# A change to a kernel

A Trainium2 kernel in Tile. Each change is traced through the code before it is run; then its result is given, and at the end why.

## The inputs

From the reference program:

~~~python
D_MODEL = 1024
BATCH = 1
SEQ = 256
DEPTH = 2
N_MIXERS = 2
EPS = 1e-6
BLOCK = 128
RET_HEADS = D_MODEL // 256
RET_DK = 256
RET_DV = 2 * RET_DK
RET_QK = RET_HEADS * RET_DK
RET_V = RET_HEADS * RET_DV
RET_IN = 2 * RET_QK + 2 * RET_V
ROPE_BASE = 10000.0
SB_HEADS = D_MODEL // 64
SB_DH = 64
SB_IN = 3 * SB_HEADS * SB_DH
D_FF = 2816
CONV_W = 3
DEPTH_2 = 1
D_MIX = D_MODEL
D_MLSTM = D_MIX // 2
D_MOBA = D_MIX - D_MLSTM
MLSTM_HEADS = 4
MLSTM_HEAD_DIM = D_MLSTM // MLSTM_HEADS
MLSTM_CHUNK = 64
CONV_WIDTH = 4
MOBA_HEADS = 8
MOBA_HEAD_DIM = D_MOBA // MOBA_HEADS
MOBA_BLOCK = 256
MOBA_TOPK = 3
MOBA_Q_CHUNK = 32
N_GROUPS = 4
EXPERTS_PER_GROUP = 8
N_EXPERTS = N_GROUPS * EXPERTS_PER_GROUP
EXPERT_TOPK = 2
D_EXPERT = 512
MOE_ROW_BLOCK = 256
IN_COLS = 4 * D_MLSTM + 2 * MLSTM_HEADS + 3 * D_MOBA
_drawn_inputs = setup_inputs
def setup_inputs(seed=0):
    out = dict(first_inputs(seed))
    for name, value in second_inputs(seed + 1).items():
        if name != "x":
            out[name + "_2"] = value
    return out
def setup_inputs(seed=0):
    import zlib
    import numpy as np
    out = dict(_drawn_inputs(seed))
    spreads = {}
    factors = {'sb_norm': 3.939,
     'b_ada_2': 3.206,
     'g_norm1_2': 8.0,
     'b_conv_2': 128.002,
     'g_mlstm_head_2': 8.0,
     'g_norm2_2': 4.693,
     'b_router_group_2': 64.0,
     'b_router_expert_2': 8.0,
     'g_final_2': 20.82}
    for name, (base, spread) in spreads.items():
        noise = np.random.default_rng([zlib.crc32(name.encode()), seed]).standard_normal(out[name].shape)
        drawn = base * np.exp(spread * noise) if base else spread * noise
        out[name] = __import__('jax').numpy.asarray(drawn.astype(out[name].dtype))
    for name, factor in factors.items():
        out[name] = (out[name] * factor).astype(out[name].dtype)
    return out
~~~

## The kernel

This version passes the check below. Parts that the changes do not touch are left out, as marked.

~~~python
import collections
import functools
from contextlib import ExitStack
import numpy as np
import concourse.bass as bass
import concourse.tile as tile
from concourse import mybir
F32 = mybir.dt.float32
F32R = mybir.dt.float32r
BF16 = mybir.dt.bfloat16
I32 = mybir.dt.int32
U32 = mybir.dt.uint32
# ... lines 13 to 15 left out
T = 256
NT = 2
D = 1024
KC = 8
EPS = 1e-6
RH = 4
FB = 22
E = 32
SL = 64
# ... lines 25 to 32 stand in the diff
        "exp": "exp_and_others"}
class Half:
    def __init__(self, st, i):
        self.st, self.i, self.q = st, i, {}
    def __getitem__(self, c):
# ... lines 38 to 41 left out
class Stream:
    def __init__(self, nc, ring, split, plan):
        self.nc, self.split, self.plan = nc, split, plan
        self.slots = [(ring, "ring", RING)] * RING
        self.at = 0
        self.nd = self.ns = self.ng = self.cur = 0
        self.raw, self.parts, self.free = {}, {}, RING
        self.done, self.tail, self.hold = set(), 0, False
        self.todo = collections.deque()
        self.quarters = [(c, h) for c, (_, _, s) in enumerate(plan) if s for h in range(4)]
        self.dve = set()
    def extend(self, pool, tag, n):
        k = (self.nd - self.at) % len(self.slots)
        self.slots = [(pool, tag, n)] * n + self.slots[k:] + self.slots[:k]
# ... lines 56 to 66 stand in the diff
            self.raw[self.nd] = t
            self.nd += 1
            self.free -= 1
    def release(self, c):
        self.raw.pop(c)
# ... lines 72 to 76 left out
    def ahead(self, n):
        while self.ns < len(self.quarters) and self.ns <= n:
# ... lines 79 to 81 left out
            src = self.raw[c][:, h * 512:h * 512 + 512]
            hi = self.split.tile([128, 512], F32R, tag="hi", name="hi", bufs=NSPLIT)
            lo = self.split.tile([128, 512], F32R, tag="lo", name="lo", bufs=NSPLIT)
# ... lines 85 to 109 left out
    def chunk(self, name):
# ... lines 111 to 113 left out
        assert self.plan[c][0] == name, (name, self.plan[c][0])
        self.cur += 1
        return c, self.raw[c]
class Body:
    COLS = {"big": 2048, "mid": 1024, "rot": 512, "row": 768, "nat": 1024, "gain": 1024, "k2": 512, "k1": 256,
            "kr": 388, "kz": 768}
    F32RS = {"big", "mid", "rot", "row"}
# ... lines 121 to 127 stand in the diff
        self.psa = None
        ctx.enter_context(tc.manual_schedule())
        self.banks("psa")
        ctx.callback(lambda: self.psa_ctx.__exit__(None, None, None))
        self.phase_ctx = None
# ... lines 133 to 140 stand in the diff
        def add(name, arr, idx=None, split=True):
            for i in (range(arr.shape[0]) if idx is None else idx):
                plan.append((name, arr[i], split))
        def ada(s, name, arr, n=8):
            add("ada", a["ada"][s], range(8 - n, 6), split=False)
            add(name, arr, [0])
            add("ada", a["ada"][s], range(6, 8), split=False)
# ... lines 148 to 186 left out
    def declare(self, pool, **bufs):
        for cls, n in bufs.items():
            self.bufs[cls] = (pool, n)
    def phase(self, name, **bufs):
        self.end_phase()
        self.phase_ctx = self.tc.tile_pool(name=name, bufs=1, side="left")
# ... lines 193 to 198 left out
    def view(self, cls, shape, name):
        pool, bufs = self.bufs[cls]
        t = pool.tile([128, self.COLS[cls]], F32R if cls in self.F32RS else F32, tag=cls, name=name, bufs=bufs)
        t = t[:, 0:int(np.prod(shape[1:]))]
        return t if len(shape) == 2 else t.rearrange("p (a b) -> p a b", a=shape[1])
    def pair(self, shape, cls, name):
        return [self.view(cls, shape, name + s) for s in "hl"]
    def small(self, name, n=2):
        return self.const.tile([128, n], F32, tag=f"sm{n}", name=name, bufs=16)
    def junk(self, n):
        return self.const.tile([128, 512], BF16, tag="junk", name="junk", bufs=1)[:, 0:n]
    def w(self, name="w"):
        return self.ps.tile([128, 512], F32, tag="w", name=name, bufs=4)
# ... lines 212 to 220 left out
    def load(self, name, shape, src, eng=None, pool=None):
        t = (pool or self.const).tile(shape, F32, name=name)
        (eng or self.nc.gpsimd).dma_start(out=t, in_=src)
        return t
    def gain(self, src):
        t = self.view("gain", [128, D], "gain")
        self.nc.gpsimd.dma_start(out=t, in_=src.partition_broadcast(128))
        return [t[:, 0:512], t[:, 512:]]
    def table(self, name):
        self.set = name
        self.nc.scalar.preload_act_table_set(SETS[name])
    def mm3(self, out, l, r, start, stop, **k):
        mm = self.nc.tensor.matmul
        mm(out, l[0], r[0], start=start, stop=False, **k)
        mm(out, l[0], r[1], start=False, stop=False, **k)
        mm(out, l[1], r[0], start=False, stop=stop, **k)
    def hilo(self, hi, lo, src):
        self.nc.scalar.activation(hi, src, AF.Copy)
        self.nc.vector.tensor_tensor(lo, src, hi.bitcast(F32), op=ALU.subtract)
    def transpose4(self, src, c0, name="tr", p=None):
        p = self.w(name) if p is None else p
        for j in range(4):
            self.nc.tensor.transpose(p[:, j * 128:j * 128 + 128], src[:, c0 + j * 128:c0 + j * 128 + 128], self.ident)
        return p
    def natural(self, name, xT, evac, mid=None):
        out = [self.w("nat_ps") for _ in range(NT)]
        for g in range(4):
# ... lines 248 to 250 left out
            for t in range(NT):
                for k in range(2):
                    kc = g * 2 + k
# ... lines 254 to 257 left out
    def transposed(self, name, xT, outs, split=False):
        if split:
            hs = [self.st.half(name) for _ in outs]
# ... lines 261 to 271 left out
    def rows(self, name, yT, accs, first, last, gate=None):
# ... lines 273 to 282 left out
        st = self.st
        hs = [st.half(name) for _ in yT]
        st.hold = True
        for i, hh in enumerate(hs):
            for h in range(2):
                part(0, i, h, hh)
        self.table(self.norm_set)
        for h in range(2):
            self.add_x(0, h, accs[0][h], gate)
            self.nh(0, h)
# ... lines 293 to 299 stand in the diff
                self.nb(0)
        self.na(1)
        st.hold = False
    def add_x(self, t, h, s, gate=None):
        nc = self.nc
        c = slice(h * 512, h * 512 + 512)
        if gate is not None:
            g = self.view("k2", [128, 512], "gx")
            nc.vector.tensor_tensor(g, s, gate[:, c], op=ALU.mult)
            s = g
        nc.vector.tensor_tensor(self.x[:, t, c], self.x[:, t, c], s, op=ALU.add)
        self.square(t, h)
    def square(self, t, h):
        if h == 0:
# ... lines 314 to 322 stand in the diff
            nc.vector.tensor_tensor(r[:, 0:1], ss[:, 0:1], ss[:, 1:2], op=ALU.add)
            return self.rsqrt(r[:, 0:1], D)
        nc.vector.tensor_scalar(r[:, 0:1], ss[:, 0:1], 1.0 / D, EPS, op0=ALU.mult, op1=ALU.add)
        if self.set == "ln":
            nc.scalar.activation(r[:, 1:2], ss[:, 1:2], AF.Ln, scale=1.0 / D, bias=r[:, 0:1])
# ... lines 328 to 334 stand in the diff
        c = s.shape[-1]
        h, y, u = [self.small(x)[:, 0:c] for x in "hyu"]
        V.tensor_scalar(h, s, 0.5 / n, 0.5 * EPS, op0=ALU.mult, op1=ALU.add)
        yi = y.bitcast(I32)
        V.tensor_scalar(yi, h.bitcast(I32), -0.5, float(0x5F3759DF - 0x00400000), op0=ALU.mult, op1=ALU.add)
        for _ in range(3):
            if eng is None:
# ... lines 342 to 360 left out
    def norm_b(self, t, y, xT):
        ps = [self.transpose4(y, h * 512, p=self.a("tr")) for h in range(2)]
# ... lines 363 to 365 left out
    def xT(self):
        return self.pair([128, KC, T], "big", "xT")
    def plain_norm(self):
        self.norm_set = "sqrt"
        y = {}
        def na(t):
            y[t] = self.norm_a(t, self.gain_next)
        def nb(t):
# ... lines 374 to 380 stand in the diff
        self.gate = more() if more else None
        self.st.ahead(self.st.ng + 1)
        self.nb(1)
        self.st.ahead(self.st.ng + 3)
        for _ in range(3):
            next(fill)
        self.fill = fill
        return self.nxT
    def filled(self):
        for _ in self.fill:
            pass
    def ada(self, s):
        nc = self.nc
        p = self.w("ada")
        for kc in range(KC):
            c, raw = self.st.chunk("ada")
            for g in range(4):
                nc.tensor.matmul(p[32 * g:32 * g + 32, 0:384], self.csil[:, kc:kc + 1].to_broadcast([128, 32]), raw[:, g * 384:g * 384 + 384],
                                 start=kc == 0, stop=kc == KC - 1)
            self.st.release(c)
            yield
        if s % 2:
            m = self.mod[:, s // 2, :]
        else:
            m = self.view("nat", [128, 384], "mod")
            nc.gpsimd.dma_start(out=m, in_=self.arr["bada"][:, s, :])
        nc.vector.tensor_tensor(m, m, p[:, 0:384], op=ALU.add)
        yield
        q = self.w("adaT")
        for j in range(3):
# ... lines 411 to 419 stand in the diff
            o = 0
            for g, lo, hi in parts:
                nc.tensor.matmul(r[:, o:o + hi - lo], self.sel[:, g, :], m[:, lo:hi], start=True, stop=True)
                o += hi - lo
            nc.scalar.activation(t[:, i * 512:i * 512 + 512], r, AF.Copy)
        return t
    def setup(self):
        nc, a = self.nc, self.arr
        V = nc.vector
# ... lines 429 to 436 left out
        zero, one = self.view("nat", [128, D], "zero"), self.const.tile([1, 128], F32, name="one")
# ... lines 438 to 442 left out
        self.gain_next = [self.a("gain") for _ in range(2)]
        for h in range(2):
            nc.tensor.matmul(self.gain_next[h], one, row[0:1, h * 512:h * 512 + 512], start=True, stop=True)
        self.ss = {}
# ... lines 447 to 460 left out
        for _ in range(n):
# ... lines 462 to 467 left out
        self.gain_next = self.gain(a["ffn_norm"][0])
# ... lines 469 to 478 left out
    def rotary(self, p):
        nc = self.nc
        src = p.rearrange("p (c t) -> p c t", c=2)
# ... lines 482 to 485 left out
        nc.vector.tensor_tensor(a, src, cos, op=ALU.mult)
        nc.vector.tensor_tensor(b, src, sin, op=ALU.mult)
# ... lines 488 to 596 left out
    def stick(self, xT):
# ... lines 598 to 603 left out
        mm = functools.partial(nc.tensor.matmul, skip_group_check=True)
        C3 = lambda t: t.rearrange("p (e c) -> p e c", e=2)
        st = {}
# ... lines 607 to 659 left out
        def av(p, o=None):
            o = self.w("av") if o is None else o
            aT, v = st.pop(("a", p)), st.pop(("v", p))
            for e in range(2):
                A = [z[:, e * 384:e * 384 + 384] for z in aT]
# ... lines 665 to 697 left out
    def affine(self, out, p, h, A, B):
        for j in range(4):
            k = h * 4 + j
            i = p[:, j * 128:j * 128 + 128]
            if h:
                self.nc.scalar.activation(out[:, j, :], i, AF.Identity, scale=A[:, k:k + 1], bias=B[:, k:k + 1])
            else:
                self.nc.vector.tensor_scalar(out[:, j, :], i, A[:, k:k + 1], B[:, k:k + 1], op0=ALU.mult, op1=ALU.add)
    def affine_T(self, t, z, A, B, xT):
        nc = self.nc
        ps = [self.transpose4(z, h * 512, p=self.a("tr")) for h in range(2)]
# ... lines 709 to 713 left out
    def entry_norm(self):
        nc = self.nc
        self.norm_set = "sqrt"
        A = self.const.tile([128, KC], F32, name="A1")
        nc.vector.scalar_tensor_tensor(A, self.modc[:, 8:16], 1.0, self.gcol[:, 0, :], op0=ALU.add, op1=ALU.mult)
        B = self.modc[:, 0:8]
        zs, xs, rs, ss = {}, {}, {}, {}
        def nh(t, h):
# ... lines 722 to 727 left out
        def na(t):
# ... lines 729 to 734 left out
            for h in range(2):
                c = slice(h * 512, h * 512 + 512)
                nc.vector.tensor_scalar(z[:, c], xs[t][:, c], rr[:, 0:1], None, op0=ALU.mult)
        def nb(t):
            if t == 0:
                self.nxT = self.xT()
            self.affine_T(t, zs[t], A, B, self.nxT)
# ... lines 742 to 748 stand in the diff
        cml = self.load("cml", [128, 1414], a["cml"], pool=pp)
        ghead = self.load("ghead", [128, 512], a["ghead"].partition_broadcast(128), pool=pp)
        self.mixc = cml, ghead, wf
    def mixers(self, xT):
        nc, a = self.nc, self.arr
        mm = nc.tensor.matmul
# ... lines 755 to 757 left out
        M2, ones = cml[:, 1158:1286], cml[:, 1286:1414]
        wg = [pp.tile([128, KC, 8], F32R, name="wg" + x) for x in "hl"]
        self.hilo(wg[0], wg[1], wf)
        small, st = self.small, self.st
        gi = pp.tile([128, NT, 8], F32, name="gi")
        lf = pp.tile([128, NT, 4], F32, name="lf")
        S = {}
# ... lines 765 to 800 left out
        def qkm_post(h):
            u, s = S.pop(("u", h)), {}
            def silu():
# ... lines 804 to 933 left out
        def mo2(i, late=False):
            for e in range(2):
                sm, su = need("p", i, e)
# ... lines 937 to 964 left out
        def nat(name, evac):
# ... lines 966 to 1015 left out
        mo3(3)
        yt(2)
        yt(3)
        self.open_experts()
# ... lines 1020 to 1034 stand in the diff
        V = nc.vector
        self.norm_set = "sqrt"
# ... lines 1037 to 1126 stand in the diff
        V.tensor_copy(inc, nb)
# ... lines 1128 to 1156 stand in the diff
        for k in range(2):
            for t in range(NT):
                b = self.mp.tile([128, 128], F32, tag="bc", name="bc", bufs=2)
                nc.vector.tensor_copy(b, src[:, t, k:k + 1].to_broadcast([128, 128]))
# ... lines 1161 to 1187 stand in the diff
        p = self.w("gu")
        for kc in range(KC):
            raw, done = chunks(kc)
            for i in range(2):
# ... lines 1192 to 1208 stand in the diff
        nc = self.nc
        p = self.w("y")
        for c in range(4):
            raw, done = chunks(c)
            for i in range(2):
                h = i ^ odd
                nc.tensor.matmul(p[64 * i:64 * i + 64, :], hT[:, c, :], raw[:, h * 512:h * 512 + 512],
                                 start=c == 0, stop=c == 3)
            done()
        return p
    def scatter_rows(self, idx, rows, wts, name):
# ... lines 1220 to 1270 stand in the diff
                    now[0] = st.chunk(name)
                    return now[0][1][:, 0:D], lambda: None
                i, raw = now[0]
# ... lines 1274 to 1320 stand in the diff
                self.add_x(t, h, accs[t][h], gate2)
# ... lines 1322 to 1328 stand in the diff
        nc, a = self.nc, self.arr
        xT = self.setup()
        self.table("silu")
        fill = self.ada(0)
        self.retention(xT, fill)
        if self.upto == 1:
            return self.dump()
        xT = self.boundary(fill, 4)
        self.table("silu")
        self.gain_next = self.gain(a["sb_norm"][0])
# ... lines 1339 to 1343 left out
        xT = self.boundary(self.ada(1))
        self.table("ln")
        self.gain_next = self.gain(a["ffn_norm"][1])
# ... lines 1347 to 1350 left out
        self.conv = self.load("conv", [128, 2 * FB, 4], a["conv"][:, 1], pool=self.pp)
        xT = self.boundary(self.ada(2))
        self.table("silu")
        self.gain_next = self.gain(a["final_norm"])
        self.entry_norm()
        self.ffn(1, xT)
        if self.upto == 4:
# ... lines 1358 to 1364 stand in the diff
            return self.dump()
        self.experts()
    def dump(self):
        self.end_phase()
        self.nc.sync.dma_start(out=self.arr["out"].rearrange("(t p) d -> p t d", p=128), in_=self.x)
# ... lines 1370 to 1373 left out
def _lay(inputs):
# ... lines 1375 to 1429 left out
    o["gcol"] = c(np.stack([g("g_norm1_2")[0], g("g_norm2_2")[0]]).reshape(2, 8, 128).transpose(2, 0, 1))
    o["g_final"] = c(g("g_final_2"))
    o["gu"] = np.stack([g("w_expert_gate_2")[0].reshape(E, 4, 2, 128, 512),
                        g("w_expert_up_2")[0].reshape(E, 4, 2, 128, 512)], 3).transpose(0, 1, 4, 2, 3, 5)
    o["gu"] = c(o["gu"].reshape(E, 4, 128, 2048))
    o["dn"] = c(g("w_expert_down_2")[0].reshape(E, 2, 2, 128, 1024).transpose(0, 1, 3, 2, 4).reshape(E, 2, 128, 2048))
# ... lines 1436 to 1447 stand in the diff
        i > j, one, full, i > j, one,
        i == j, zero, none, i == j, zero,
        NEG * (i < j), zero, none, NEG * (i < j), zero,
        i <= j, full], 1).astype(f)
    o["ident"] = np.eye(128, dtype=f)
    pos = np.arange(T, dtype=np.float64)
# ... lines 1454 to 1456 left out
    lg = np.log(1.0 - 2.0 ** (-5.0 - np.arange(RH)))
# ... lines 1458 to 1461 left out
        for kt, (off, q0) in enumerate(((0, 0), (256, 128))):
# ... lines 1463 to 1480 left out
~~~

## The check

Each version is built for the chip and then run in the instruction-level simulator with its race detector on. The run must end, and the outputs must be finite and agree with the reference within bounds. A version can fail by a data race, a semaphore race, a deadlock, NaN or inf, wrong values, a read of memory that it has not written, or a refusal by the build. The simulator fills memory that was never written with NaN and refuses most reads of bytes that still belong to an earlier tile. Tile gives a tile its slot at its first write; tiles of one tag take their slots in the order in which the code first writes them, while other ready work may be reordered; a deadlock over slots is found when the kernel is built.

## Change 1, to the kernel above

~~~diff
--- before.py
+++ after.py
@@ -25,8 +25,9 @@
 XB = 7
 NEG = -1.0e30
 RING = 8
-RING2 = 1
-RING3 = 5
+RING2 = 3
+RING3 = 6
+FAR = 4096.0
 NSPLIT = 8
 AHEAD = 6
 SETS = {"sqrt": "sqrt_and_others", "silu": "silu_and_others", "ln": "natural_log_exp_and_others",
@@ -56,11 +57,19 @@
         self.at = self.nd
         self.free += n
         self.fill()
+    def buffer(self):
+        pool, tag, n = self.slots[(self.nd - self.at) % len(self.slots)]
+        return pool.tile([128, 2048], F32, tag=tag, name=tag, bufs=n)
+    def spare(self):
+        assert self.nd >= len(self.plan) and self.free > 0
+        t = self.buffer()
+        self.nd += 1
+        self.free -= 1
+        return t
     def fill(self):
         while self.nd < len(self.plan) and self.free > 0:
-            pool, tag, n = self.slots[(self.nd - self.at) % len(self.slots)]
             src = self.plan[self.nd][1]
-            t = pool.tile([128, 2048], F32, tag=tag, name=tag, bufs=n)
+            t = self.buffer()
             w = src.shape[-1] // (4 if self.nd < 2 else 1)
             for o in range(0, src.shape[-1], w):
                 self.nc.sync.dma_start(out=t[:, o:o + w], in_=src[:, o:o + w])
@@ -121,7 +130,7 @@
     def __init__(self, ctx, tc, a, upto=99):
         self.tc, self.nc, self.arr, self.ctx, self.upto = tc, tc.nc, a, ctx, upto
         pool = lambda name, **k: ctx.enter_context(tc.tile_pool(name=name, bufs=1, **k))
-        self.bufs = {}
+        self.bufs, self.route_tiles = {}, {}
         self.const = pool("const", side="left")
         ringp = pool("ringp", side="left")
         self.ps = pool("ps", space=PSUM)
@@ -133,8 +142,10 @@
         self.right = ExitStack()
         ctx.push(self.right)
         self.xp = self.right.enter_context(tc.tile_pool(name="xp", bufs=1, side="right"))
-        self.declare(self.const, nat=3, gain=1)
+        self.declare(self.const, gain=1)
         self.declare(self.xp, big=2)
+        self.natp_ctx = tc.tile_pool(name="natp", bufs=1, side="left")
+        self.declare(self.natp_ctx.__enter__(), nat=3)
         self.st = Stream(self.nc, ringp, self.xp, self.plan())
     def plan(self):
         a, plan = self.arr, []
@@ -293,7 +304,11 @@
         self.na(0)
         for h in range(2):
             for i, hh in enumerate(hs):
+                if h and i == len(hs) // 2:
+                    self.nm(0)
                 part(1, i, h, hh)
+            if h:
+                self.nl(1)
             self.add_x(1, h, accs[1][h], gate)
             self.nh(1, h)
             if not h:
@@ -314,9 +329,9 @@
             self.ss[t] = self.small("ss")
         self.nc.scalar.activation(self.junk(512), self.x[:, t, h * 512:h * 512 + 512], AF.Square,
                                   accum_out=self.ss[t][:, h:h + 1])
-    def rstd_x(self, t):
-        return self.rstd(self.ss[t])
-    def rstd(self, ss):
+    def rstd_x(self, t, out=None):
+        return self.rstd(self.ss[t], out)
+    def rstd(self, ss, out=None):
         nc = self.nc
         r = self.small("rs")
         if self.set == "exp":
@@ -328,7 +343,9 @@
             nc.scalar.activation(r[:, 1:2], r[:, 1:2], AF.Exp, scale=-0.5)
         else:
             nc.scalar.activation(r[:, 1:2], ss[:, 1:2], AF.Sqrt, scale=1.0 / D, bias=r[:, 0:1])
-            nc.vector.reciprocal(r[:, 1:2], r[:, 1:2])
+            out = r[:, 1:2] if out is None else out
+            nc.vector.reciprocal(out, r[:, 1:2])
+            return out
         return r[:, 1:2]
     def rsqrt(self, s, n, sign=False, eng=None):
         V = eng or self.nc.vector
@@ -374,7 +391,10 @@
             if t == 0:
                 self.nxT = self.xT()
             self.norm_b(t, y[t], self.nxT)
-        self.nh, self.na, self.nb = lambda t, h: None, na, nb
+        self.hooks(na, nb)
+    def hooks(self, na, nb, nh=None, nm=None, nl=None):
+        none = lambda *a: None
+        self.nh, self.na, self.nb, self.nm, self.nl = nh or none, na, nb, nm or none, nl or none
     def boundary(self, fill, n=8, more=None):
         for _ in range(n - 2):
             next(fill)
@@ -411,9 +431,8 @@
             nc.tensor.transpose(q[:, j * 128:j * 128 + 128], m[:, j * 128:j * 128 + 128], self.ident)
         nc.vector.tensor_copy(self.modc[:, s * 12:s * 12 + 12].rearrange("p (g j) -> p g j", g=4),
                               q[:, 0:384].rearrange("p (j g r) -> p g j r", j=3, r=32)[:, :, :, 0])
-    def spread(self, s, cls):
-        nc = self.nc
-        t = self.view(cls, [128, D], "gate")
+    def spread(self, s, t):
+        nc = self.nc
         m = self.mod[:, s // 2, :]
         for i, parts in enumerate((((1, 128, 384), (2, 0, 256)), ((2, 256, 384), (3, 0, 384)))):
             r = self.w("gate")
@@ -742,7 +761,7 @@
             for h in range(2):
                 c = slice(h * 512, h * 512 + 512)
                 nc.gpsimd.tensor_scalar(self.x[:, t, c], xs[t][:, c], rs[t], None, op0=ALU.mult)
-        self.nh, self.na, self.nb = nh, na, nb
+        self.hooks(na, nb, nh)
     def mix_consts(self):
         a, pp = self.arr, self.pp
         wf = self.load("wgf", [128, KC, 8], a["w_gates"], pool=pp)
@@ -1020,15 +1039,19 @@
         self.router_norm()
         self.rows("mix", [[z[:, j, :] for z in yT] for j in range(4, 8)], accs, False, True, gate=self.gate)
     def open_experts(self):
-        a = self.arr
+        nc, a = self.nc, self.arr
         self.end_phase()
+        self.natp_ctx.__exit__(None, None, None)
         mp = self.mp = self.ctx.enter_context(self.tc.tile_pool(name="mp", bufs=1, side="left"))
         self.declare(mp, k2=2)
-        tt = self.tt = {}
-        for n, shape in (("wr", [128, KC, 36]), ("br", [128, 36]), ("iota", [128, T]), ("lt", [128, 128]),
-                         ("on", [128, 128]), ("pidx", [128, 36])):
-            src = a[n].partition_broadcast(128) if n == "br" else a[n]
-            tt[n] = self.load(n, shape, src, pool=mp)
+        rc = self.load("rc", [128, 482], a["rc"], pool=mp)
+        cols, o = {}, 0
+        for n, w in (("io", 129), ("first", 32), ("past", 32), ("slot", 32), ("xslot", 1), ("lt", 128), ("on", 128)):
+            cols[n] = rc[:, o:o + w]
+            o += w
+        self.rc = cols
+        self.wr = self.load("wr", [128, KC, 36], a["wr"], pool=mp)
+        self.br = self.load("br", [128, 36], a["br"].partition_broadcast(128), pool=mp)
         self.st.extend(mp, "ring2", RING2)
     def router_norm(self):
         nc = self.nc
@@ -1037,90 +1060,123 @@
         A = self.A2 = self.mp.tile([128, KC], F32, name="A2")
         V.scalar_tensor_tensor(A, self.modc[:, 32:40], 1.0, self.gcol[:, 1, :], op0=ALU.add, op1=ALU.mult)
         B = self.B2 = self.modc[:, 24:32]
-        z = self.z = [None, None]
-        hT = [self.mp.tile([128, 4, T], F32, tag="Y", name="hx", bufs=2) for _ in range(2)]
+        p = self.w("brp")
+        for kc in range(KC):
+            nc.tensor.matmul(p[:, 0:36], B[:, kc:kc + 1].to_broadcast([128, 128]), self.wr[:, kc, :],
+                             start=kc == 0, stop=kc == KC - 1)
+        V.tensor_tensor(self.br, self.br, p[:, 0:36], op=ALU.add)
+        V.tensor_tensor(self.wr, self.wr, A[:, :, None].to_broadcast([128, KC, 36]), op=ALU.mult)
+        self.rx = self.mp.tile([128, NT], F32, name="rx")
+        hT, ps = {}, {}
         def na(t):
-            r = self.rstd_x(t)
-            z[t] = self.view("nat", [128, D], "z2")
-            for h in range(2):
-                c = slice(h * 512, h * 512 + 512)
-                V.tensor_scalar(z[t][:, c], self.x[:, t, c], r, None, op0=ALU.mult)
+            if t == 0:
+                self.rstd_x(t, self.rx[:, t:t + 1])
+        def tr(t, h, act):
+            if h == 0:
+                hT[t] = self.mp.tile([128, KC, 128], F32, tag=("Y", "xgp")[t], name="hx", bufs=1)
+            p = self.transpose4(self.x[:, t, :], h * 512, p=self.w("tr"))
+            c = slice(h * 4, h * 4 + 4)
+            p = p.rearrange("p (j t) -> p j t", j=4)
+            if act:
+                nc.scalar.activation(hT[t][:, c, :], p, AF.Copy)
+            else:
+                V.tensor_copy(hT[t][:, c, :], p)
         def nb(t):
-            if t == 0:
-                self.logits = self.w("logits")
-            ps = [self.transpose4(z[t], h * 512, p=self.w("tr")) for h in range(2)]
-            for h, p in enumerate(ps):
-                self.affine(hT[h][:, :, t * 128:t * 128 + 128], p, h, A, B)
+            tr(t, 0, True)
+            tr(t, 1, False)
+        def logits(t):
+            p = self.w("logits")
             for kc in range(KC):
-                nc.tensor.matmul(self.logits[:, t * 36:t * 36 + 36], hT[kc // 4][:, kc % 4, t * 128:t * 128 + 128],
-                                 self.tt["wr"][:, kc, :], start=kc == 0, stop=kc == KC - 1)
-        self.nh, self.na, self.nb = lambda t, h: None, na, nb
-    def route(self):
-        nc, tt = self.nc, self.tt
+                nc.tensor.matmul(p[:, 0:36], hT[t][:, kc, :], self.wr[:, kc, :], start=kc == 0, stop=kc == KC - 1)
+            return p
+        def last():
+            tr(1, 1, False)
+            self.rstd_x(1, self.rx[:, 1:2])
+            self.table("exp")
+            q = self.rank(0)
+            p = logits(1)
+            self.position(0, q)
+            self.choose(1, p)
+            self.position(1, self.rank(1))
+        self.last = last
+        self.hooks(na, nb, nm=lambda t: self.choose(t, logits(t)), nl=lambda t: tr(t, 0, True))
+    def rt(self, name, *shape, dt=F32):
+        if name not in self.route_tiles:
+            self.route_tiles[name] = self.mp.tile([128, *shape], dt, name=name)
+        return self.route_tiles[name]
+    def choose(self, t, p):
+        nc, rc = self.nc, self.rc
         V = nc.vector
-        sm = lambda name, *shape, dt=F32: self.mp.tile([128, *shape], dt, name=name)
-        mm = nc.tensor.matmul
-        p = self.logits
-        lg = p[:, 0:72].rearrange("p (t c) -> p t c", t=NT)
-        gp, eb = sm("gp", NT, 8), sm("eb", NT, 32)
-        br = lambda lo, hi: tt["br"][:, None, lo:hi].to_broadcast([128, NT, hi - lo])
-        V.memset(gp, NEG)
-        V.tensor_tensor(gp[:, :, 0:4], lg[:, :, 0:4], br(0, 4), op=ALU.add)
-        V.tensor_tensor(eb, lg[:, :, 4:36], br(4, 36), op=ALU.add)
-        gm, gx, em, ex = sm("gm", NT, 8), sm("gx", NT, 8, dt=U32), sm("em", NT, 8), sm("ex", NT, 8, dt=U32)
-        gi, ei = sm("gif", NT, 1), sm("eif", NT, 2)
-        for t in range(NT):
-            V.max(gm[:, t, :], gp[:, t, :])
-            V.max_index(gx[:, t, :], gm[:, t, :], gp[:, t, :])
-        V.tensor_copy(gi, gx[:, :, 0:1])
-        pen = sm("pen", NT, 4)
-        io = tt["iota"]
-        V.tensor_tensor(pen, io[:, None, 0:4].to_broadcast([128, NT, 4]), gi.to_broadcast([128, NT, 4]),
-                        op=ALU.is_equal)
-        V.tensor_scalar(pen, pen, 1.0, -NEG, op0=ALU.subtract, op1=ALU.mult)
-        for t in range(NT):
-            e3 = eb[:, t, :].rearrange("p (g e) -> p g e", g=4)
-            V.tensor_tensor(e3, e3, pen[:, t, :, None].to_broadcast([128, 4, 8]), op=ALU.add)
-            V.max(em[:, t, :], eb[:, t, :])
-            V.max_index(ex[:, t, :], em[:, t, :], eb[:, t, :])
-        V.tensor_copy(ei, ex[:, :, 0:2])
-        OH = [sm(f"oh{k}", NT, 32) for k in range(2)]
+        rt = self.rt
+        gp, eb, gm, em = rt("gp", NT, 8), rt("eb", NT, 32), rt("gm", NT, 8), rt("em", NT, 8)
+        gx, ex = rt("gx", NT, 8, dt=U32), rt("ex", NT, 8, dt=U32)
+        gi, ei = rt("gi", NT, 1), rt("ei", NT, 2)
+        OH = [rt(f"oh{k}", NT, 32) for k in range(2)]
+        M, pen = rt("M", NT, 32), rt("pen", NT, 4)
+        if t == 0:
+            V.memset(gp, NEG)
+        r = self.rx[:, t:t + 1]
+        V.scalar_tensor_tensor(gp[:, t, 0:4], p[:, 0:4], r, self.br[:, 0:4], op0=ALU.mult, op1=ALU.add)
+        V.scalar_tensor_tensor(eb[:, t, :], p[:, 4:36], r, self.br[:, 4:36], op0=ALU.mult, op1=ALU.add)
+        V.max(gm[:, t, :], gp[:, t, :])
+        V.max_index(gx[:, t, :], gm[:, t, :], gp[:, t, :])
+        V.tensor_copy(gi[:, t, :], gx[:, t, 0:1])
+        V.tensor_scalar(pen[:, t, :], rc["io"][:, 0:4], gi[:, t, :], NEG, op0=ALU.not_equal, op1=ALU.mult)
+        e3 = eb[:, t, :].rearrange("p (g e) -> p g e", g=4)
+        V.tensor_tensor(e3, e3, pen[:, t, :, None].to_broadcast([128, 4, 8]), op=ALU.add)
+        V.max(em[:, t, :], eb[:, t, :])
+        V.max_index(ex[:, t, :], em[:, t, :], eb[:, t, :])
+        V.tensor_copy(ei[:, t, :], ex[:, t, 0:2])
+        io = rc["io"][:, 0:32]
+        V.tensor_scalar(OH[0][:, t, :], io, ei[:, t, 0:1], None, op0=ALU.is_equal)
+        V.scalar_tensor_tensor(M[:, t, :], io, ei[:, t, 1:2], OH[0][:, t, :], op0=ALU.is_equal, op1=ALU.add)
+        V.tensor_scalar(OH[1][:, t, :], io, ei[:, t, 1:2], None, op0=ALU.is_equal)
+    def rank(self, t):
+        mm, rc, M = self.nc.tensor.matmul, self.rc, self.rt("M")
+        q = self.w("next")[:, 0:32]
+        mm(q, rc["on"][0:1, :], rc["first"][0:1, :], start=True, stop=False)
+        if t:
+            mm(q, rc["on"], M[:, 0, :], start=False, stop=False)
+        mm(q, rc["lt"], M[:, t, :], start=False, stop=True)
+        return q
+    def position(self, t, q):
+        V, rt = self.nc.vector, self.rt
+        lim, tmp, pos = rt("lim", 32), rt("tmp", 32), rt("pos", NT, 2)
+        V.tensor_tensor(lim, q, self.rc["past"], op=ALU.is_ge)
+        V.scalar_tensor_tensor(lim, lim, FAR, q, op0=ALU.mult, op1=ALU.add)
         for k in range(2):
-            V.tensor_tensor(OH[k], io[:, None, 0:32].to_broadcast([128, NT, 32]),
-                            ei[:, :, k:k + 1].to_broadcast([128, NT, 32]), op=ALU.is_equal)
-        M = sm("M", NT, 32)
-        V.tensor_tensor(M, OH[0], OH[1], op=ALU.add)
-        p = self.w("cum")
-        mm(p[:, 0:32], tt["lt"], M[:, 0, :], start=True, stop=True)
-        mm(p[:, 32:64], tt["on"], M[:, 0, :], start=True, stop=False)
-        mm(p[:, 32:64], tt["lt"], M[:, 1, :], start=False, stop=True)
-        mm(p[:, 64:96], tt["on"], M[:, 0, :], start=True, stop=False)
-        mm(p[:, 64:96], tt["on"], M[:, 1, :], start=False, stop=True)
-        rank = sm("rank", NT, 2)
-        tmp = sm("tmp", 32)
-        for t in range(NT):
-            for k in range(2):
-                V.scalar_tensor_tensor(tmp, OH[k][:, t, :], 1.0, p[:, t * 32:t * 32 + 32], op0=ALU.mult,
-                                       op1=ALU.mult, accum_out=rank[:, t, k:k + 1])
-        ok, pos = sm("ok", NT, 2), sm("pos", NT, 2)
-        V.tensor_scalar(ok, rank, float(SL), None, op0=ALU.is_lt)
-        V.scalar_tensor_tensor(pos, ei, float(SL), rank, op0=ALU.mult, op1=ALU.add)
-        V.scalar_tensor_tensor(pos, pos, 1.0, ok, op0=ALU.add, op1=ALU.mult)
-        V.tensor_scalar(pos, pos, 1.0, None, op0=ALU.subtract)
-        self.pos = pos
-        yield
-        ng, se, wt, d = sm("ng", NT), sm("se", NT), sm("wt", NT, 2), sm("d", NT)
-        V.tensor_scalar(ng, gm[:, :, 0], -1.0, None, op0=ALU.mult)
-        ge = sm("ge", 4)
+            V.scalar_tensor_tensor(tmp, rt(f"oh{k}")[:, t, :], 1.0, lim, op0=ALU.mult, op1=ALU.mult,
+                                   accum_out=pos[:, t, k:k + 1])
+    def weights(self):
+        nc = self.nc
+        P, rt = nc.gpsimd, self.rt
+        gm, em, gp = rt("gm"), rt("em"), rt("gp")
+        ng, se, d, ge = rt("ng", NT), rt("se", NT), rt("d", NT), rt("ge", 4)
+        P.tensor_scalar(ng, gm[:, :, 0], -1.0, None, op0=ALU.mult)
         for t in range(NT):
             nc.scalar.activation(ge, gp[:, t, 0:4], AF.Exp, bias=ng[:, t:t + 1], accum_out=se[:, t:t + 1])
-        V.tensor_tensor(d, em[:, :, 1], em[:, :, 0], op=ALU.subtract)
+        P.tensor_tensor(d, em[:, :, 1], em[:, :, 0], op=ALU.subtract)
         nc.scalar.activation(d, d, AF.Exp)
+    def route_rest(self):
+        nc, rc, rt = self.nc, self.rc, self.rt
+        V = nc.vector
+        pos, ei = rt("pos"), rt("ei")
+        OH = [rt("oh0"), rt("oh1")]
+        se, d, wt = rt("se"), rt("d"), rt("wt", NT, 2)
         V.scalar_tensor_tensor(se, d, 1.0, se, op0=ALU.add, op1=ALU.mult)
         V.reciprocal(wt[:, :, 0], se)
         V.tensor_tensor(wt[:, :, 1], wt[:, :, 0], d, op=ALU.mult)
-        cnt, nb, inc, inc2 = sm("cnt", 32), sm("nb", 32), sm("inc", 32), sm("inc2", 32)
-        V.tensor_copy(cnt, p[:, 64:96])
+        self.rowsb = [rt(name, 2 * T) for name in ("posr", "wtr")]
+        for r, src in zip(self.rowsb, (pos, wt)):
+            yield
+            self.spread_rows(r, src)
+        yield
+        p = self.w("count")[:, 0:32]
+        M = rt("M")
+        for t in range(NT):
+            nc.tensor.matmul(p, rc["on"], M[:, t, :], start=t == 0, stop=t == NT - 1)
+        cnt, nb, inc, inc2 = rt("cnt", 32), rt("nb", 32), rt("inc", 32), rt("inc2", 32)
+        V.tensor_copy(cnt, p)
         V.tensor_scalar(nb, cnt, float(SL), None, op0=ALU.is_gt)
         for j in (2, 3):
             V.scalar_tensor_tensor(nb, cnt, float(j * SL), nb, op0=ALU.is_gt, op1=ALU.add)
@@ -1128,29 +1184,28 @@
         for sft in (1, 2, 4, 8, 16):
             V.tensor_copy(inc2, inc)
             V.tensor_tensor(inc[:, sft:], inc2[:, sft:], inc2[:, :32 - sft], op=ALU.add)
-        off = sm("off", 32)
+        yield
+        off, tmp = rt("off", 32), rt("tmp")
         V.tensor_tensor(off, inc, nb, op=ALU.subtract)
-        xo, xp = sm("xo", NT, 2), sm("xp", NT, 2)
+        xo, xp, ok = rt("xo", NT, 2), rt("xp", NT, 2), rt("ok", NT, 2)
         for t in range(NT):
             for k in range(2):
                 V.scalar_tensor_tensor(tmp, OH[k][:, t, :], 1.0, off, op0=ALU.mult, op1=ALU.mult,
                                        accum_out=xo[:, t, k:k + 1])
-        V.scalar_tensor_tensor(xp, xo, float(SL), rank, op0=ALU.mult, op1=ALU.add)
-        V.tensor_scalar(xp, xp, float(SL - 1), None, op0=ALU.subtract)
-        V.tensor_scalar(ok, ok, -1.0, 1.0, op0=ALU.mult, op1=ALU.add)
+        V.tensor_scalar(ok, pos, FAR, None, op0=ALU.is_ge)
+        V.tensor_tensor(xo, xo, ei, op=ALU.subtract)
+        V.scalar_tensor_tensor(xp, xo, float(SL), pos, op0=ALU.mult, op1=ALU.add)
+        V.tensor_scalar(xp, xp, -(FAR + SL), None, op0=ALU.add)
         V.tensor_tensor(xp, xp, ok, op=ALU.mult)
-        V.tensor_scalar(xp, xp, 1.0, None, op0=ALU.subtract)
         self.xpos = xp
-        tab = sm("tab", 9)
+        yield
+        tab = rt("tab", 9)
         for i in range(8):
             V.tensor_scalar(tmp, inc, float(i), 0.0, op0=ALU.is_le, op1=ALU.add, accum_out=tab[:, i:i + 1])
         V.tensor_scalar(tab[:, 0:8], tab[:, 0:8], float(E - 1), None, op0=ALU.min)
         V.tensor_copy(tab[:, 8:9], inc[:, 31:32])
-        self.tabi = sm("tabi", 9, dt=I32)
+        self.tabi = rt("tabi", 9, dt=I32)
         V.tensor_copy(self.tabi, tab)
-        self.rowsb = [sm(name, 2 * T) for name in ("posr", "wtr")]
-        for r, src in zip(self.rowsb, (pos, wt)):
-            self.spread_rows(r, src)
     def spread_rows(self, r, src):
         nc = self.nc
         p = self.w("rows")
@@ -1161,27 +1216,38 @@
                 o = k * T + t * 128
                 nc.tensor.matmul(p[:, o:o + 128], b, self.ident, start=True, stop=True)
         nc.scalar.activation(r, p, AF.Copy)
-    def gather(self, pos, io, add, n, tag, bufs):
-        nc = self.nc
-        oh = self.mp.tile([128, NT, n], F32, tag=f"goh{n}", name="goh", bufs=2)
-        o1 = self.mp.tile([128, NT, n], F32, tag=f"goh{n}", name="go1", bufs=2)
-        for t in range(NT):
+    def one_hot(self, pos, first, n, ts=range(NT)):
+        V = self.nc.vector
+        pq = pos
+        if first:
+            pq = self.small("pq", 4).rearrange("p (t k) -> p t k", t=NT)
+            V.tensor_scalar(pq, pos, -float(first), None, op0=ALU.add)
+        oh, o1 = [self.mp.tile([128, NT, 128], F32, tag="goh", name="goh", bufs=2)[:, :, 0:n] for _ in range(2)]
+        for t in ts:
             for k, d in enumerate((oh, o1)):
-                nc.vector.tensor_scalar(d[:, t, :], io, add, pos[:, t, k:k + 1], op0=ALU.add, op1=ALU.is_equal)
-        nc.vector.tensor_tensor(oh, oh, o1, op=ALU.add)
-        xg = self.mp.tile([128, KC, n], F32, tag=tag, name="xg", bufs=bufs)
-        per = 512 // n
-        for k0 in range(0, KC, per):
+                V.tensor_scalar(d[:, t, :], self.rc["io"][:, 1:n + 1], pq[:, t, k:k + 1], self.rx[:, t:t + 1],
+                                op0=ALU.is_equal, op1=ALU.mult)
+        V.tensor_tensor(oh, oh, o1, op=ALU.add)
+        return oh
+    def gather(self, oh, n, xg=None):
+        nc = self.nc
+        if xg is None:
+            xg = self.mp.tile([128, KC, n], F32, tag="xgp", name="xg", bufs=1)
+        for k0 in range(0, KC, 4):
             p = self.w("xg")
-            for j in range(per):
+            for t in range(NT):
+                for j in range(4):
+                    kc = k0 + j
+                    nc.tensor.matmul(p[:, j * n:j * n + n], self.x[:, t, kc * 128:kc * 128 + 128], oh[:, t, :],
+                                     start=t + j == 0, stop=t + j == NT + 2, skip_group_check=True)
+            for j in range(4):
                 kc = k0 + j
-                for t in range(NT):
-                    nc.tensor.matmul(p[:, j * n:j * n + n], self.z[t][:, kc * 128:kc * 128 + 128], oh[:, t, :],
-                                     start=t == 0, stop=t == NT - 1)
-            for j in range(per):
-                kc = k0 + j
-                nc.scalar.activation(xg[:, kc, :], p[:, j * n:j * n + n], AF.Identity,
-                                     scale=self.A2[:, kc:kc + 1], bias=self.B2[:, kc:kc + 1])
+                A, B = self.A2[:, kc:kc + 1], self.B2[:, kc:kc + 1]
+                i, o = p[:, j * n:j * n + n], xg[:, kc, :]
+                if k0:
+                    nc.vector.tensor_scalar(o, i, A, B, op0=ALU.mult, op1=ALU.add)
+                else:
+                    nc.scalar.activation(o, i, AF.Identity, scale=A, bias=B)
         return xg
     def gate_up(self, xs, chunks):
         nc = self.nc
@@ -1192,17 +1258,18 @@
                 nc.tensor.matmul(p[64 * i:64 * i + 64, :], xs(kc), raw[:, i * 512:i * 512 + 512],
                                  start=kc == 0, stop=kc == KC - 1)
             done()
-        h = self.mp.tile([128, 512], F32, tag="h", name="h", bufs=2)
+        h = self.mp.tile([128, 512], F32, tag="h", name="h", bufs=1)
         nc.scalar.activation(h[64:128, :], p[0:64, :], AF.Silu)
         nc.vector.tensor_tensor(h[64:128, :], h[64:128, :], p[64:128, :], op=ALU.mult)
         return h
-    def h_T(self, h):
+    def h_T(self, h, hT=None):
         nc = self.nc
         p = self.w("hT")
         for j in range(4):
             nc.tensor.transpose(p[:, j * 64:j * 64 + 64], h[64:128, j * 128:j * 128 + 128],
                                 self.ident[64:128, 64:128])
-        hT = self.mp.tile([128, 4, 64], F32, tag="hT", name="hT", bufs=2)
+        if hT is None:
+            hT = self.mp.tile([128, 4, 64], F32, tag="hT", name="hT", bufs=1)
         nc.vector.tensor_copy(hT, p[:, 0:256].rearrange("p (j s) -> p j s", j=4))
         return hT
     def down(self, hT, chunks, odd):
@@ -1220,51 +1287,54 @@
         nc = self.nc
         u = self.mp.tile([128, 2 * T], F32, tag="k2", name="su", bufs=2)
         nc.vector.scalar_tensor_tensor(u, rows, idx, wts, op0=ALU.is_equal, op1=ALU.mult)
-        s = self.mp.tile([128, T], F32, tag="S", name=name, bufs=4)
+        s = self.mp.tile([128, T], F32, tag="S", name=name, bufs=2)
         nc.vector.tensor_tensor(s, u[:, 0:T], u[:, T:], op=ALU.add)
         return s
-    def overflow(self, tt, gate2):
+    def overflow(self, gate2):
         nc, a, tc, mp = self.nc, self.arr, self.tc, self.mp
+        sums, ow, v = [self.st.spare() for _ in range(3)]
+        sums = sums.rearrange("p (t d) -> p t d", t=NT)
+        rows, u, xg = v[:, 0:512], v[:, 512:1024], v[:, 1024:1536].rearrange("p (k n) -> p k n", k=KC)
+        hT = v[:, 1536:1792].rearrange("p (j s) -> p j s", j=4)
         n = nc.values_load(self.tabi[0:1, 8:9], min_val=0, max_val=XB)
         with tc.If(n > 0):
+            nc.vector.memset(sums, 0.0)
             with tc.For_i(0, n, 1):
                 ev = nc.values_load(self.tabi[0:1, 0:1], engines=(mybir.EngineType.SP,), min_val=0, max_val=E - 1)
                 def loads(src):
                     def get(c):
-                        t = mp.tile([128, D], F32, tag="ow", name="ow", bufs=1)
+                        t = ow[:, c % 2 * D:c % 2 * D + D]
                         nc.sync.dma_start(out=t, in_=src[bass.ds(ev, 1), c // 2, :, c % 2 * D:c % 2 * D + D])
                         return t, lambda: None
                     return get
-                xg = self.gather(self.xpos, tt["iota"][:, 0:SL], 0.0, SL, "xgs", 1)
+                self.gather(self.one_hot(self.xpos, 0, SL), SL, xg)
                 h = self.gate_up(lambda kc: xg[:, kc, :], loads(a["gu"]))
-                p = self.down(self.h_T(h), loads(a["dn"]), 0)
-                y = mp.tile([128, 512], F32, tag="h", name="ys", bufs=2)
+                p = self.down(self.h_T(h, hT), loads(a["dn"]), 0)
+                y = mp.tile([128, 512], F32, tag="h", name="ys", bufs=1)
                 nc.scalar.activation(y, p, AF.Copy)
-                rows = mp.tile([128, 2 * T], F32, tag="k2", name="xr", bufs=2)
                 self.spread_rows(rows, self.xpos)
-                s = self.scatter_rows(tt["pidx"][:, 32:33], rows, self.rowsb[1], "Sx")
+                s = self.scatter_rows(self.rc["xslot"], rows, self.rowsb[1], "Sx")
                 for t in range(NT):
                     for j in range(2):
                         o = self.w("ox")
                         r = slice(64 * j, 64 * j + 64)
                         nc.tensor.matmul(o, s[r, t * 128:t * 128 + 128], y[r, :], start=True, stop=True)
-                        u = mp.tile([128, 512], F32, tag="k2", name="ou", bufs=2)
                         c = slice(j * 512, j * 512 + 512)
                         nc.vector.tensor_tensor(u, o, gate2[:, c], op=ALU.mult)
-                        nc.vector.tensor_tensor(self.x[:, t, c], self.x[:, t, c], u, op=ALU.add)
+                        nc.vector.tensor_tensor(sums[:, t, c], sums[:, t, c], u, op=ALU.add)
                 nc.vector.tensor_scalar(self.xpos, self.xpos, float(SL), None, op0=ALU.subtract)
                 t8 = mp.tile([128, 8], I32, tag="t8", name="t8", bufs=1)
                 nc.vector.tensor_copy(t8[:, 0:7], self.tabi[:, 1:8])
                 nc.vector.tensor_copy(self.tabi[:, 0:7], t8[:, 0:7])
+            nc.vector.tensor_tensor(self.x, self.x, sums, op=ALU.add)
     def experts(self):
-        nc, a, st, mp, tt = self.nc, self.arr, self.st, self.mp, self.tt
+        nc, a, st, mp = self.nc, self.arr, self.st, self.mp
+        self.last()
         self.right.close()
         r3 = self.ctx.enter_context(self.tc.tile_pool(name="r3", bufs=1, side="right"))
         st.extend(r3, "ring3", RING3)
-        self.nb(1)
-        route = self.route()
-        next(route)
-        S, Y, xg, hs, hTs = {}, {}, {}, {}, {}
+        pos = self.rt("pos")
+        S, Y, xg, oh, hs, hTs = {}, {}, {}, {}, {}, {}
         def stream(name):
             def get(c):
                 if c % 2 == 0:
@@ -1274,47 +1344,53 @@
                 return raw[:, D:], lambda: st.release(i)
             now = [None]
             return get
-        def prep(q):
-            xg[q] = self.gather(self.pos, tt["iota"][:, 0:128], float(q * 128), 128, "xgp", 2)
+        def hot(q):
+            oh[q] = self.one_hot(pos, q * 128, 128)
         def slots(p):
-            S[p] = [self.scatter_rows(tt["pidx"][:, j * 16 + p:j * 16 + p + 1], self.rowsb[0], self.rowsb[1], "S")
+            S[p] = [self.scatter_rows(self.rc["slot"][:, j * 16 + p:j * 16 + p + 1], *self.rowsb, "S")
                     for j in range(2)]
-            Y[p] = mp.tile([128, 2, 512], F32, tag="Y", name="Y", bufs=2)
         def dn(e):
             p = self.down(hTs.pop(e), stream("dn"), e % 2)
-            y = Y[e // 2]
-            o = e % 2
+            if e % 2 == 0:
+                Y[0] = mp.tile([128, 2, 512], F32, tag="Y", name="Y", bufs=1)
+            y, o = Y[0], e % 2
             nc.scalar.activation(y[0:64, o, :], p[0:64, :], AF.Copy)
             nc.scalar.activation(y[64:128, 1 - o, :], p[64:128, :], AF.Copy)
         def sc(p):
-            s, y = S.pop(p), Y.pop(p)
+            s, y = S.pop(p), Y.pop(0)
             for t in range(NT):
                 for j in range(2):
                     nc.tensor.matmul(accs[t][j], s[j][:, t * 128:t * 128 + 128], y[:, j, :], start=p == 0,
                                      stop=p == E // 2 - 1)
-        prep(0)
-        self.gain_next = self.gain(a["g_final"])
+        hot(0)
+        self.weights()
+        self.table("silu")
+        xg[0] = self.gather(oh.pop(0), 128)
+        rest = self.route_rest()
         accs = self.accs()
-        for e in range(E + 2):
+        for e in range(E + 1):
+            q, odd = e // 2, e % 2
             if e < E:
-                hs[e] = self.gate_up(lambda kc: xg[e // 2][:, kc, (e % 2) * SL:(e % 2) * SL + SL], stream("gu"))
-                if e == 0:
-                    for _ in route:
-                        pass
-                    self.table("silu")
-                    gate2 = self.spread(3, "nat")
-                if e % 2 == 0:
-                    slots(e // 2)
-            if 1 <= e <= E:
+                hs[e] = self.gate_up(lambda kc: xg[q][:, kc, odd * SL:odd * SL + SL], stream("gu"))
+                if odd:
+                    slots(q)
+                    if q + 1 < E // 2:
+                        hot(q + 1)
+            if e:
                 dn(e - 1)
             if e < E:
                 hTs[e] = self.h_T(hs.pop(e))
-                if e % 2 == 0 and e + 2 < E:
-                    prep(e // 2 + 1)
-            if e >= 3 and e % 2 == 1:
-                sc((e - 3) // 2)
-            if e == 9:
-                self.overflow(tt, gate2)
+            if odd and q + 1 < E // 2:
+                xg[q + 1] = self.gather(oh.pop(q + 1), 128)
+            if e and not odd:
+                sc(q - 1)
+            for _ in range(1 if e else 3):
+                next(rest, None)
+            if e == E - 2:
+                gain = st.spare()
+                nc.sync.dma_start(out=gain[:, 0:D], in_=a["g_final"].partition_broadcast(128))
+                gate2 = self.spread(3, gain[:, D:])
+                self.overflow(gate2)
         self.table("sqrt")
         for t in range(NT):
             for h in range(2):
@@ -1322,7 +1398,7 @@
             r = self.rstd_x(t)
             for h in range(2):
                 c = slice(h * 512, h * 512 + 512)
-                nc.vector.scalar_tensor_tensor(self.x[:, t, c], self.x[:, t, c], r, self.gain_next[h],
+                nc.vector.scalar_tensor_tensor(self.x[:, t, c], self.x[:, t, c], r, gain[:, c],
                                                op0=ALU.mult, op1=ALU.mult)
                 nc.sync.dma_start(out=a["out"][t * 128:t * 128 + 128, c], in_=self.x[:, t, c])
     def run(self):
@@ -1358,7 +1434,7 @@
             return self.dump()
         self.phase("mix", mid=4, rot=6, row=3, kr=6, k2=4)
         self.mix_consts()
-        xT = self.boundary(self.ada(3), more=lambda: self.spread(1, "gain"))
+        xT = self.boundary(self.ada(3), more=lambda: self.spread(1, self.view("gain", [128, D], "gate")))
         self.table("ln")
         self.mixers(xT)
         if self.upto == 5:
@@ -1436,12 +1512,11 @@
     w = np.concatenate([g("w_router_group_2")[0], g("w_router_expert_2")[0]], 1)
     o["wr"] = c(w.reshape(8, 128, 36).transpose(1, 0, 2))
     o["br"] = np.concatenate([g("b_router_group_2")[0], g("b_router_expert_2")[0]])
-    o["iota"] = c(np.broadcast_to(np.arange(T, dtype=f), (128, T)))
     i, j = np.arange(128)[:, None], np.arange(128)[None, :]
-    o["lt"] = (i < j).astype(f)
-    o["on"] = np.ones((128, 128), f)
-    p16 = np.arange(16)[None, :] * 128
-    o["pidx"] = np.concatenate([p16 + i, p16 + (i + 64) % 128, i % 64, i, i, i], 1).astype(f)
+    first = 1 + SL * np.arange(E)[None, :] + 0 * i
+    p16 = 1 + np.arange(16)[None, :] * 128
+    o["rc"] = np.concatenate([np.arange(129)[None, :] + 0 * i, first, first + SL, p16 + i, p16 + (i + 64) % 128,
+                              1 + i % 64, i < j, np.ones((128, 128))], 1).astype(f)
     one, zero = np.ones((128, 1)), np.zeros((128, 1))
     full, none = np.ones((128, 128)), np.zeros((128, 128))
     o["cml"] = np.concatenate([
~~~

### Trace

1. Hunks in order.
 - Constants: `RING2 = 3`, `RING3 = 6`, new `FAR = 4096.0`.
 - `Stream.buffer`/`spare` hand out 8 KiB ring slots after the plan ends.
 - `nat` moves from `const` to a left pool `natp`, closed in `open_experts`.
 - `rows` gains hooks `nm(0)` and `nl(1)`; `rstd` gains `out`; `hooks` sets all five.
 - `spread` takes a destination.
 - `open_experts`: one `rc` table [128,482], plus `wr` and `br`.
 - `router_norm`: logits from raw x, with A folded into `wr`, B into `br`, and rstd in `rx`.
 - `route` becomes `choose`/`rank`/`position`/`weights`/`route_rest`.
 - `gather` splits into `one_hot` and `gather`; tags `Y`, `xgp`, `h`, `hT` go to 1 buffer, `S` to 2.
 - `overflow` uses three spares and `sums`, and runs at e = 30. The expert loop is reordered and the final gain comes from a spare. `_lay` builds `rc`.

2. Table columns: `cols` widths are 129+32+32+32+1+128+128 = 482. The host concatenates 129, 32, 32, 16+16, 1, 128, 128 in that order. Names and columns agree, and `slot` column `j*16+p` is `p16` block j, pair p.

3. Space. `nat` was 3·4096 = 12288 bytes and is now freed before `mp`. Within `mp`, ring2 grows by 16384. Savings: Y 4096, xgp 4096, xgs 2048, goh 1024, h 2048, hT 1024, S 2048, ow 4096, about 260 of tables. That is about 20700, plus nat's 12288, so the left side falls by about 16 KiB. On the right, `r3` is 6·8192 = 49152. `xp` had big 2·8192 plus hi and lo 8·2048 each, also 49152. Hence no new peak appears.

4. Does anything read `nat` after `natp` closes? The printed later uses were `z2` and `spread(3,"nat")`, both removed; `ada(3)` takes `self.mod`. `add_x` uses `k2`, redeclared in `mp`. The mixers' omitted middle comes before `open_experts`, so its use would be legal.

5. Hooks in `rows`. `nb(0)` follows x[0] complete and transposes both halves into hT[0] (tag Y). In h = 1, at i = 2 of 4, `nm(0)` runs `choose(0, logits(0))`; `rx[:,0:1]` was written by `na(0)` with set "sqrt". `nl(1)` transposes half 0 of row tile 1, finished by `add_x(1,0)`. Half 1 is transposed in `last`, after `add_x(1,1)`. No half is read early.

6. Algebra: logits = rstd·(x·(A·wr)) + (br + B·wr). `brp` broadcasts B columns as the stationary operand and accumulates 8 kc, so `br` gets the B term. `choose` reads one PSUM operand `p` with SBUF `br`, legal under the Trainium skill's one-PSUM-input rule for VectorE. `gp` is memset to NEG for both t before columns 0:4 are filled. `pen` is 0 for the chosen group, -1e30 otherwise.

7. Positions. `rank`: K = 1 ones times `first` gives 1+64e; `lt` adds earlier tokens; for t = 1, `on`·M[0] adds tile 0. `past` = 1+64(e+1), so rank ≥ 64 gains 4096. For e = 0, rank 0: pos 1, matched by `io[:,1:129]` at slot 0. For e = 31, rank 63: pos 2048; minus 1920 gives 128, the last slot. An overflow pos is at least 4161, less 1920 still above 128. `rt("M")` without a shape is called after `choose(0)` created it.

8. Overflow slots: xp = 64(off−e) + (1+64e+rank+4096) − 4160 = 64·off + rank − 63. Rank 64 at off 0 gives 1, matching `io` 1..64 and `xslot` 1+i%64. Others become 0 and later negative, so they match nothing.

9. Does the new `gather` lose partial sums, with four column groups in one bank? Only t = 0, j = 0 has start. The Trainium skill's PSUM page says first_mm clears the whole bank over the quadrants and leaves later groups' bits clear. Then j = 1..3 at t = 0 overwrite, and t = 1 adds. Stop falls at t+j = 4, the last matmul. Columns are disjoint, which is the allowed idiom. One engine evacuates each tile.

10. Single-buffer tags by trips.
 - e = 0: gate_up writes h, h_T reads it, writes hT. Three `next` calls finish both `rowsb` rows.
 - e = 1: gate_up reads xg[0]; slots(0) fills S; dn(0) reads hT and opens Y; h_T(1) rewrites hT; gather then writes xgp.
 - e = 2: dn(1) fills the rest of Y; sc(0) frees S and Y before slots(1).
 - e = 29 gathers q = 15; e = 31 fills slots(15); e = 32 runs dn(31) and sc(15).
 Every reuse follows its last reader in code order. `hx` for t = 1 is read by logits(1) before xg[0] takes xgp.
 `w` tiles in `last`: q and p live together, two of four.

11. Spares at e = 30: outstanding chunks are gu 31 (4), dn 30 (2), dn 31 (2), 8 in all. With 8+3+6 = 17 slots, 9 are free and nd equals the plan length. Four spares are needed, so the asserts hold. Remaining releases only call `fill` with nothing left.

12. Overflow clashes: hT(30) is live under bufs=1, but the loop passes its own `hT` inside `v`. S[14] and Y were popped by sc(14). `h` and `ys` follow one another, with h read by `h_T` first. v splits 512+512+512+256 = 1792 ≤ 2048. `sums` is memset inside the If before the loop adds, and x changes only after the loop, so every trip gathers the unmodified x. All 16 pair gathers precede e = 30.
 `sums`, `ow` and `v` get their first write inside the block while requested outside; their slots' former chunks were fully read. Tile's dependencies cover the waits; across trips the back edge is a barrier.

13. Other reads: `weights` runs with table "exp" before `table("silu")`; GpSimd touches SBUF only, as its PSUM ban demands. `route_rest` ends by e = 3, long before `tabi` is loaded. Final rows read `gain[:, c]` in 0:D and `gate2` in D:2D, both written at e = 30.

14. Weighing: no fault was found. The riskiest access is the spare tiles first written inside If and For. It is closed by `assert self.nd >= len(self.plan) and self.free > 0` with 9 free slots, and by the memset before the adds. The forecast is a pass, with residual doubt about slot handling over control flow and the unprinted mixers lines.

Verdict before the run: it passes the check (chance of passing: 77 in 100).

### Result

The version passed the check.

## Why change 1 passed

A near version deadlocked:

~~~text
DeadlockException: Deadlock detected!
Tile xg_13010 (needed by I-12979, BassTileConditionalBlock from kernel.py::1297) is waiting for a slot of tag 'xgp' of pool 'mp' (bufs=1); all of that tag's slots are held by xg_12883.
If the tiles on a line above must be live at the same time, raise bufs= for their tag or give some of them another tag.
  line 1549, in kernel: with tile.TileContext(nc) as tc:
~~~

From that version to this one:

~~~diff
--- before.py
+++ after.py
@@ -1230,7 +1230,8 @@
         V.tensor_tensor(oh, oh, o1, op=ALU.add)
         return oh
-    def gather(self, oh, n):
-        nc = self.nc
-        xg = self.mp.tile([128, KC, 128], F32, tag="xgp", name="xg", bufs=1)[:, :, 0:n]
+    def gather(self, oh, n, xg=None):
+        nc = self.nc
+        if xg is None:
+            xg = self.mp.tile([128, KC, n], F32, tag="xgp", name="xg", bufs=1)
         for k0 in range(0, KC, 4):
             p = self.w("xg")
@@ -1262,5 +1263,5 @@
         nc.vector.tensor_tensor(h[64:128, :], h[64:128, :], p[64:128, :], op=ALU.mult)
         return h
-    def h_T(self, h):
+    def h_T(self, h, hT=None):
         nc = self.nc
         p = self.w("hT")
@@ -1268,5 +1269,6 @@
             nc.tensor.transpose(p[:, j * 64:j * 64 + 64], h[64:128, j * 128:j * 128 + 128],
                                 self.ident[64:128, 64:128])
-        hT = self.mp.tile([128, 4, 64], F32, tag="hT", name="hT", bufs=1)
+        if hT is None:
+            hT = self.mp.tile([128, 4, 64], F32, tag="hT", name="hT", bufs=1)
         nc.vector.tensor_copy(hT, p[:, 0:256].rearrange("p (j s) -> p j s", j=4))
         return hT
@@ -1291,7 +1293,8 @@
     def overflow(self, gate2):
         nc, a, tc, mp = self.nc, self.arr, self.tc, self.mp
-        sums, ow, u = [self.st.spare() for _ in range(3)]
+        sums, ow, v = [self.st.spare() for _ in range(3)]
         sums = sums.rearrange("p (t d) -> p t d", t=NT)
-        rows, u = u[:, 0:512], u[:, 512:1024]
+        rows, u, xg = v[:, 0:512], v[:, 512:1024], v[:, 1024:1536].rearrange("p (k n) -> p k n", k=KC)
+        hT = v[:, 1536:1792].rearrange("p (j s) -> p j s", j=4)
         n = nc.values_load(self.tabi[0:1, 8:9], min_val=0, max_val=XB)
         with tc.If(n > 0):
@@ -1305,7 +1308,7 @@
                         return t, lambda: None
                     return get
-                xg = self.gather(self.one_hot(self.xpos, 0, SL), SL)
+                self.gather(self.one_hot(self.xpos, 0, SL), SL, xg)
                 h = self.gate_up(lambda kc: xg[:, kc, :], loads(a["gu"]))
-                p = self.down(self.h_T(h), loads(a["dn"]), 0)
+                p = self.down(self.h_T(h, hT), loads(a["dn"]), 0)
                 y = mp.tile([128, 512], F32, tag="h", name="ys", bufs=1)
                 nc.scalar.activation(y, p, AF.Copy)
~~~

The weakest place is `overflow` running at e = 30 while pair 15 is unfinished. `xg[15]` was gathered at e = 29 and is read again by `gate_up` at e = 31. The hT made at e = 30 is read by `dn(30)`, also at e = 31. Both tags, `xgp` and `hT`, have one buffer.

The near version's `gather` always took a new `tag="xgp"` tile inside the conditional block. Its message has xg_13010, needed by `BassTileConditionalBlock`, waiting on the only slot, held by xg_12883, likely `xg[15]`. That slot frees only after `gate_up(31)`. Likely that call must follow the block, because its `w` and `h` tiles come after the block's tiles of those tags. The block therefore waited for its own successor.

In the passing version, `xg, hT` are slices of spare `v`, handed in by `self.gather(..., SL, xg)` and `self.h_T(h, hT)`. The block then asks for no `xgp` or `hT` slot. The hT half of the near fault is not run on its own; the message names only `xgp`.

Rules: the slot wait comes from the message, tag order from Tile's stated behaviour, the lifetimes from the code.

On a chip. No chip run of this version is shown, and a pass in the simulator leaves that open.

The trace in hindsight. The forecast was right. Step 12 decided most of it: it saw that hT(30) is live and that the loop passes its own hT inside `v`. It never says that `xg[15]` is live across the block; "All 16 pair gathers precede e = 30" served only to show x unmodified. The exact wait in the near message was thus left unclosed. Recounted: 482 columns, about 20.7 KB saved, 17 slots with 8 outstanding and 9 free, 1792 of 2048 columns, route_rest's sixth `next` at e = 3. The pass settles, for the build, the doubt over slots of spares first written inside If and For; whether the run entered that block is not shown. Step 4's remark on the mixers rested on left-out lines.

To carry over. When a tag is cut to one buffer, list each tile of it still to be read after a conditional block, and check that nothing inside the block, helpers included, takes a slot of that tag.
